# A change to a kernel

A Trainium2 kernel in Tile. Each change is traced through the code before it is run; then its result is given, and at the end why.

## The inputs

From the reference program:

~~~python
D_MODEL = 1024
BATCH = 1
SEQ = 512
DEPTH = 1
D_MIX = D_MODEL
C_CONV = D_MIX // 2
C_POOL = D_MIX - C_CONV
CONV_HEADS = 8
CONV_WIDTH = 31
POOL_WINDOWS = (2, 4, 8, 16)
N_POOL_GROUPS = len(POOL_WINDOWS)
POOL_GROUP = C_POOL // N_POOL_GROUPS
D_IN = 2 * C_CONV + C_POOL
D_FF = ((8 * D_MODEL // 3 + 255) // 256) * 256
RMS_EPS = 1e-6
LN_EPS = 1e-5
DEPTH_2 = 2
CHUNK = 64
Q_BLOCK = 128
N_A_LAYERS = DEPTH_2 // 2
N_B_LAYERS = DEPTH_2 - N_A_LAYERS
HEAD_DIM = 64
FOX_HEADS = D_MODEL // HEAD_DIM
DIFF_HEADS = D_MODEL // (2 * HEAD_DIM)
DIFF_V_DIM = 2 * HEAD_DIM
D_FF_2 = 2816
CONV_WIDTH_2 = 3
ROPE_THETA = 10000.0
RMS_EPS_2 = 1e-5
DN_ALPHA = (2 * DEPTH_2) ** 0.25
DN_BETA = (8 * DEPTH_2) ** -0.25
_drawn_inputs = setup_inputs
def setup_inputs(seed=0):
    out = dict(first_inputs(seed))
    for name, value in second_inputs(seed + 1).items():
        if name != "x":
            out[name + "_2"] = value
    return out
def setup_inputs(seed=0):
    import zlib
    import numpy as np
    out = dict(_drawn_inputs(seed))
    spreads = {}
    factors = {'b_in': 5.846, 'ln_b': 5.491, 'b_subln_g_2': 8.0, 'ffn_conv_b_2': 6.331}
    for name, (base, spread) in spreads.items():
        noise = np.random.default_rng([zlib.crc32(name.encode()), seed]).standard_normal(out[name].shape)
        drawn = base * np.exp(spread * noise) if base else spread * noise
        out[name] = __import__('jax').numpy.asarray(drawn.astype(out[name].dtype))
    for name, factor in factors.items():
        out[name] = (out[name] * factor).astype(out[name].dtype)
    return out
~~~

## The kernel

This version passes the check below. Parts that the changes do not touch are left out, as marked.

~~~python
import math
from contextlib import ExitStack, contextmanager
from functools import partial
from itertools import chain, cycle
import numpy as np
import concourse.bass as bass
import concourse.tile as tile
from concourse import mybir
from concourse._compat import with_exitstack
F32 = mybir.dt.float32
F32R = mybir.dt.float32r
BF16 = mybir.dt.bfloat16
# ... lines 13 to 17 left out
P = 128
S = 512
D = 1024
NT = S // P
KD = D // P
D_FF = 2816
NF = D_FF // P
# ... lines 25 to 27 left out
DIFF_HEADS = 8
# ... lines 29 to 34 left out
LEAD = 4
# ... lines 36 to 51 left out
        self.tiles, self.n = tiles, tiles[0].shape[1]
# ... lines 53 to 57 left out
class Half:
# ... lines 59 to 70 left out
    def mms(self, j, *tiles):
        self.fetch(j)
        for i in tiles:
            if i not in self.ps:
                self.ps[i] = self.net.acc.tile([P, 512], F32, name="ta", tag="acc")
            c = slice(i * P, (i + 1) * P)
            lh, ll = self.ops[j]
            self.net.mm3(self.ps[i], (lh[:, c], ll[:, c]), self.pieces[j], j == 0, j == self.kt - 1)
class Net:
    def __init__(self, ctx, tc, a):
        self.ctx, self.tc, self.nc, self.a = ctx, tc, tc.nc, a
        nc = self.nc
        pool = lambda name, bufs=1, **kw: ctx.enter_context(tc.tile_pool(name=name, bufs=bufs, **kw))
        self.const = pool("const")
        self.big = pool("big")
        self.raw = pool("raw", 2)
        self.wp = pool("wp", 4)
        self.rows = pool("rows", 2)
        self.sm = pool("sm", 4)
        self.dram = pool("dram", 1, space=DRAM)
# ... lines 91 to 93 left out
        self.xt = pool("xt")
        self.new_xt()
        self.ident = self.const.tile([P, P], F32, name="ident")
        self.vec = self.const.tile([P, V_N], F32, name="vec")
        self.mhalf = self.const.tile([P, NT], F32, name="mhalf")
# ... lines 99 to 112 stand in the diff
        return (self.nc.scalar.activation(hi, src, AF.Copy),
                (engine or self.nc.vector).tensor_tensor(lo, src, hi.bitcast(F32), op=ALU.subtract))
    def _sources(self):
        a = self.a
        def packed(w, n):
            for c in range(n):
                yield w[c], 2048
        def ffn(w):
            yield from packed(a[w + "_lead"], LEAD)
            yield from blocks(w)
# ... lines 123 to 137 stand in the diff
                j = 0
                while j < kt:
                    k = order[j]
                    n = min(4, kt - j)
                    yield w[k * P:(k + n) * P, half * 512:half * 512 + 512].rearrange("(k p) c -> p k c", p=P), n * 512
                    j += n
        seq = range(KD)
# ... lines 145 to 208 stand in the diff
            self.loaded += [lambda o=o: ([flat[:, o:o + 1024]], None) for o in range(0, n, 1024)]
            return True
        self.nc.sync.dma_start(out=flat, in_=src[:, :2048])
        two = None
        def begin():
            nonlocal two
            two = self.more.tile([P, 3, 512], F32, name="raw", tag="raw")
            self.nc.sync.dma_start(out=two[:, 0, :], in_=src[:, 2048:])
            return [flat[:, 1024:]], None
        self.nc.gpsimd.dma_start(out=raw[:, 0:4:2, :], in_=raw[:, 1:4:2, :], accum_op=ALU.add)
        def more():
            gp(two[:, 1, :], raw[:, 2, :], raw[:, 1, :], op=ALU.add)
            gp(two[:, 2, :], two[:, 1, :], two[:, 0, :], op=ALU.add)
            return [two[:, 1:3, :].rearrange("p s c -> p (s c)")], None
        self.loaded += [begin, more, lambda: ([flat[:, :1024]], None), lambda: ([two[:, 0, :]], None)]
        return True
    def _convert(self):
        while len(self.loaded) < LOAD_AHEAD and self._load():
            pass
# ... lines 228 to 234 stand in the diff
            for src in parts:
                n = math.prod(src.shape[1:])
# ... lines 237 to 252 stand in the diff
            for i in self.converted[-n]:
                es.enter_context(self.tc.issue_after(i.ins))
            yield
    def piece(self):
        while len(self.ready) < 1 + AHEAD and self._convert():
            pass
        return self.ready.pop(0)
# ... lines 260 to 263 left out
    def rstd(self, var, n, eps, scale=1.0):
        nc = self.nc
        t = self.sm.tile([P, NT], F32, name="rs_t", tag="rs_t")
        nc.vector.tensor_scalar(t[:, :n], var, scale, eps, op0=ALU.mult, op1=ALU.add)
# ... lines 268 to 270 left out
    def to_xt(self, y, i, affine=None):
        nc = self.nc
        for b in range(2):
# ... lines 274 to 281 left out
            last = self.split(self.xh[:, c[0], c[1]], self.xl[:, c[0], c[1]], pt)
# ... lines 283 to 340 left out
        self.nc.scalar.activation(g, b, AF.Copy, scale=ALPHA)
# ... lines 342 to 345 left out
    def turn(self, last=False, n=NT):
# ... lines 347 to 357 left out
    def f_tile(self, ps, piece, t0=0, t1=S):
        wh, wl = piece
# ... lines 360 to 362 left out
    def f_phase(self, chunks, evac, lead=2):
        new = lambda: self.acc.tile([P, S], F32, name="fa", tag="acc")
# ... lines 365 to 372 left out
        for c, tiles in head:
# ... lines 374 to 379 left out
    def sums(self, g, new, tmp, zs):
        A, B = slice(0, 4), slice(4, 8)
        t, u = slice(0, 256), slice(256, 512)
        here = lambda k, q: (self.xh[:, k, q], self.xl[:, k, q])
        gp = self.nc.gpsimd.tensor_tensor
        for x, (k, q) in zip(tmp, ((A, t), (A, u), (B, t), (B, u))):
            h, l = here(k, q)
            gp(x, h.bitcast(F32), l.bitcast(F32), op=ALU.add)
        b11, b12, b21, b22 = tmp
        ops = ((b11, b22, ALU.add), (b11, b12, ALU.add), (b21, b22, ALU.add), (b21, b11, ALU.subtract), (b12, b22, ALU.subtract))
        n, z = len(zs), {}
        def add(m):
            if m < len(ops):
                z[m] = zs[m % n]()
                x, y, op = ops[m]
                gp(z[m], x, y, op=op)
        for m in range(n):
            add(m)
        g.update({2: here(A, t), 5: here(B, u), 1: new(1), 6: new(6), 7: new(7), 4: here(B, t), 3: here(A, u)})
        for m, i in enumerate((1, 6, 7, 4, 3)):
            yield
            self.split(*g[i], z[m])
            add(m + n)
    def fast_chunk(self, g, done, apart):
        nc = self.nc
        w0, w1, w2 = [self.piece() for _ in range(3)]
        part = lambda w, h: tuple(x[:, 512 * h:512 * h + 512] for x in w)
        r1, a22, r3, r4, r2, a11 = part(w0, 0), part(w0, 1), part(w1, 0), part(w1, 1), part(w2, 0), part(w2, 1)
        def product(ps, w, b, first=True, **kw):
# ... lines 409 to 419 left out
        on, kw = dict(first=False, skip_group_check=True), dict(skip_group_check=True)
# ... lines 421 to 425 left out
        with self.tc.high_priority(offset=250):
# ... lines 427 to 429 left out
        with self.tc.high_priority(offset=250):
# ... lines 431 to 447 left out
        for half, tail in enumerate((2, tail)):
# ... lines 449 to 477 left out
    def block1_mix(self, g):
        nc, tc, a = self.nc, self.tc, self.a
        with ExitStack() as es:
# ... lines 481 to 494 left out
            with tc.manual_schedule(engines={mybir.EngineType.PE, mybir.EngineType.Activation, mybir.EngineType.DVE}):
                junk = cva[:, 0:2, :].rearrange("p a b -> p (a b)")
                norm = lambda i: (self.yp.tile([P, D], F32, name="y", tag="y"), self.rms_stat(i, junk))
                scale = lambda i, yr: self.rms_scale(i, g, *yr)
                n0, n1 = norm(0), norm(1)
                scale(0, n0)
                scale(1, n1)
# ... lines 502 to 505 left out
                scale(2, n2)
                self._convert()
                n3 = norm(3)
                self.to_xt(n2[0], 2)
                scale(3, n3)
# ... lines 511 to 516 stand in the diff
            nc.gpsimd.dma_start(out=inv, in_=a["inv"].rearrange("p (g c) -> p g c", c=16))
            wpr = ta()
            nc.gpsimd.dma_start(out=wpr.rearrange("p (g c) -> p g c", c=P), in_=a["w_pool"].rearrange("g p c -> p g c"))
            wph = one.tile([P, 512], F32R, name="wph")
            wpl = one.tile([P, 512], F32R, name="wpl")
            with tc.issue_after(last[0].ins), tc.issue_after(last[1].ins):
                self.split(wph, wpl, wpr)
            w = lambda c, j: self.v(V_WDW + c * TAPS + j)
            tw = [one.tile([P, 4 * TAPS], F32R, name=f"tw{e}") for e in "hl"]
            with tc.issue_after(last[0].ins), tc.issue_after(last[1].ins):
                self.split(*tw, self.v(V_WDW, 4 * TAPS))
            diag = {}
            def diagonals(c):
                dh = tmp.tile([P, NPE[c], P], F32R, name="dh", tag="dh", bufs=1)
                dl = tmp.tile([P, NPE[c], P], F32R, name="dl", tag="dl", bufs=1)
                with tc.issue_after(last[0].ins), tc.issue_after(last[1].ins):
                  for j in range(NPE[c]):
                    q = c * TAPS + j
                    nc.scalar.activation(dh[:, j, :], self.ident, AF.Copy, scale=tw[0].bitcast(F32)[:, q:q + 1])
                    nc.scalar.activation(dl[:, j, :], self.ident, AF.Copy, scale=tw[1].bitcast(F32)[:, q:q + 1])
                diag[c] = dh, dl
            def glu(c, pa, pb):
# ... lines 539 to 541 left out
                nc.vector.scalar_tensor_tensor(u[:, PAD:], pa, self.v(V_BIN + c), sg, op0=ALU.add, op1=ALU.mult)
# ... lines 543 to 547 left out
            def conv(c, u):
                part = tmp.tile([P, S], F32, name="part", tag="part")
# ... lines 550 to 598 left out
            def evac(c, pa, pb):
                c = IN_ORDER[c]
                behind()
                if c < 4:
# ... lines 603 to 605 left out
                    waiting.append(partial(conv_pe, c, uh, ul, *conv(c, u)))
                else:
                    for q, ps in enumerate((pa, pb)):
                        i = 2 * (c - 4) + q
                        with tc.high_priority(offset=400):
                            p = next(ps_)
                            nc.scalar.activation(p[:, 16:], ps, AF.Identity, bias=self.v(V_BIN + 8 + i))
                            waiting.append(partial(pool_pe, *pool_group(i, p)))
            self.f_phase(6, evac, lead=1)
            behind()
            def conv_norm():
                norm = []
                for i in range(NT):
# ... lines 619 to 627 left out
                    nc.vector.tensor_scalar(n, pt, mv[:, 0:1], r, op0=ALU.subtract, op1=ALU.mult)
                    norm.append(n)
                for c in range(4):
# ... lines 631 to 634 left out
                    nc.scalar.activation(z, pt.rearrange("p a b -> p (a b)"), AF.Silu, bias=self.v(V_LNB + c), scale=self.v(V_LNG + c))
                    self.split(*ysel(c), z)
            conv_norm()
            g = self.row(R_FFN)
            def out(i, half, ps):
                x = self.X[:, i, half * 512:(half + 1) * 512]
                nc.vector.tensor_tensor(x, ps, x, op=ALU.add)
                if half:
# ... lines 643 to 648 stand in the diff
            pool, self.fz = (fs.enter_context(self.tc.tile_pool(name=n, bufs=1)) for n in ("sums", "fz"))
            self.f_phase(LEAD, evac)
            rows = lambda r: hT[:, r:r + 2, :].rearrange("p a (b c) -> p (a b) c", c=256)
            tmp = [rows(NF - KD + 2 * i) for i in range(4)]
            zs = [lambda i=i: rows(LEAD + 2 * i) for i in range(5)]
            new = lambda n: tuple(pool.tile([P, 4, 256], F32R, name=f"g{n}{e}") for e in "hl")
            b = {}
            with self.behind(3), self.tc.issue_after(self.powed.ins):
                for _ in self.sums(b, new, tmp, zs):
# ... lines 658 to 663 stand in the diff
                    ps = {}
# ... lines 665 to 685 stand in the diff
        self.hp.append(es.enter_context(self.tc.tile_pool(name="hp", bufs=6, reuse_waits="tile")))
# ... lines 687 to 693 stand in the diff
        def mms(ps, a, ca, b, cb, start, stop, tiles=(0, 1), **kw):
            for i in tiles:
                c, d = slice(256 * ca + i * P, 256 * ca + i * P + P), slice(512 * cb, 512 * cb + 512)
                self.mm3(ps[i], (a[0][:, c], a[1][:, c]), (b[0][:, d], b[1][:, d]), start, stop, **kw)
        def add(i, half, ps, op=ALU.add, begin=False):
            x = self.X[:, i, 512 * half:512 * half + 512]
            if begin:
                first(x, ps, op)
            else:
                TT(x, x, ps, op=op)
        def run(fetch, products, tail, wait=False):
            ops = []
            for g in range(G):
                while len(ops) < min(G, g + 1 + FETCH):
                    ops.append(fetch(len(ops)))
                if g < G - tail:
# ... lines 710 to 716 left out
            for f in products:
                for g in range(G - tail, G):
                    f(g, *ops[g])
                f(None)
        def product(ps, a, ca, b, cb, begin, then):
            kw = {} if begin else on
            def f(g, *ops):
                if g is None:
                    then()
                else:
                    mms(ps, ops[a], ca, ops[b], cb, begin and g == 0, g == G - 1, **kw)
            return f
        def fetch1(g):
            if g + 1 < G:
                self.ahead.append(self.pair(hT, g + 1))
            return *self.ahead.pop(0), self.piece(), self.piece()
        def end1():
            for i in (0, 1):
                add(i, 0, R[i], begin=True)
        def end2():
            for i in (0, 1):
                add(i, 0, W[i])
        def end3():
            for i in (0, 1):
# ... lines 741 to 759 stand in the diff
                done(i)
        self.pinned.enter_context(self.tc.manual_schedule(engines={mybir.EngineType.PE}))
        self.biases()
        run(fetch2, [product(R, 0, 1, 1, 0, False, end5), product(Q, 0, 0, 1, 1, False, end6)], 2)
        ops, tail = {}, 8 if last else 5
        def third(g):
# ... lines 766 to 774 stand in the diff
            mms(R, *third(g), False, False, **on)
        for g in range(G - tail, G):
            third(g)
        if not last:
            self.new_xt()
        for i in (0, 1):
            if self.turns:
                self.turn(n=1)
# ... lines 783 to 789 stand in the diff
        with ExitStack() as es:
            pool = lambda name, bufs=1: es.enter_context(tc.tile_pool(name=name, bufs=bufs))
            hT = pool("hT").tile([P, NF, S], F32, name="hT")
            tmp = pool("fft", 2)
            self.more = pool("more", 2)
            self.hp = [pool("early", 2)]
            def evac(c, pg, pu):
                s = tmp.tile([P, S], F32, name="sg", tag="sg")
# ... lines 798 to 803 stand in the diff
                self.turns.append(partial(self.to_xt, self.X[:, i, :], i))
            self.down(es, hT, lambda x, ps, op: nc.vector.tensor_tensor(x, x, ps, op=op), done)
    def residual(self, g, b, n):
        nc = self.nc
        def out(i, half, ps):
            x = self.X[:, i, half * 512:(half + 1) * 512]
            nc.vector.scalar_tensor_tensor(x, x, ALPHA, ps, op0=ALU.mult, op1=ALU.add)
            if half:
                self.ln_xt(i, g, b, n)
        return out
    def conv_ffn(self, layer, last):
        nc, tc, a = self.nc, self.tc, self.a
        with ExitStack() as es:
            pool = lambda name, bufs=1: es.enter_context(tc.tile_pool(name=name, bufs=bufs))
            hT = pool("hT").tile([P, NF, S], F32, name="hT")
# ... lines 819 to 821 left out
            def tapped(m, ps, t):
                w = lambda j: self.v(V_CW + (layer * 44 + m) * 3 + j)
                nc.scalar.activation(t, ps, AF.Identity, bias=self.v(V_CB + layer * 44 + m), scale=w(2))
                nc.vector.scalar_tensor_tensor(t[:, 1:], ps[:, :S - 1], w(1), t[:, 1:], op0=ALU.mult, op1=ALU.add)
                nc.vector.scalar_tensor_tensor(t[:, 2:], ps[:, :S - 2], w(0), t[:, 2:], op0=ALU.mult, op1=ALU.add)
                return t
            def evac(c, pg, pv):
                g = tapped(c, pg, hT[:, c, :])
                v = tapped(NF + c, pv, tmp.tile([P, S], F32, name="tv", tag="tv"))
# ... lines 831 to 836 stand in the diff
            if last:
                self.pinned.close()
    def scores_mask(self, pool, name):
        nc = self.nc
# ... lines 841 to 847 left out
    def projections(self, done):
        for m in range(len(done)):
            piece = self.piece()
            ps = self.acc.tile([P, S], F32, name="pj", tag="acc")
            for k in range(KD):
                c = slice(k * P, (k + 1) * P)
                self.mm3(ps, (piece[0][:, c], piece[1][:, c]), (self.xh[:, k, :], self.xl[:, k, :]), k == 0, k == KD - 1)
                if k == KD - 1:
                    done[m](m // 2, ps)
                yield
    def fast_projections(self, done, g):
        for m in range(8):
            yield from self.fast_chunk(g, lambda e, ps: done[e](m, ps), False)
# ... lines 861 to 868 left out
    def places(self, pool):
        t = {}
        def new(n):
            if n == 1:
                return tuple(pool.tile([P, 4, 256], F32R, name=f"g{n}{e}") for e in "hl")
            if not t:
                t[0] = self.big.tile([P, 4, 4, 256], F32R, name="g67", tag="X")
            return tuple(t[0][:, 2 * (n - 6) + e] for e in range(2))
        return new
    def paired(self, pool, src, scale=1.0, query=False, bufs=2):
# ... lines 879 to 897 left out
    def fox(self):
        nc, tc, a = self.nc, self.tc, self.a
        with ExitStack() as es:
            pool = lambda name, bufs=1: es.enter_context(tc.tile_pool(name=name, bufs=bufs))
            self.more = pool("more")
            one = pool("fox")
            two = pool("fox2", 2)
# ... lines 905 to 908 left out
            def v_out(i, half, ps):
                src = ps.rearrange("p (j e d) -> p j e d", e=2, d=64)
                dst = va[:, 4 * half:4 * half + 4, i]
                hi, lo = dst[:, :, 0:4:3, :], dst[:, :, 1:3, :]
                self.split(hi, lo, src)
            self.fz = two
            sums, g = None, {}
            def lhs_v(k, half):
                nonlocal sums
                if k == 4 and not half:
                    self.spill()
                    f32 = lambda tag, c: two.tile([P, c], F32, name="sum", tag=tag)[:, :1024].rearrange("p (a b) -> p a b", b=256)
                    sums = self.sums(g, self.places(one), [f32(tag, 1024) for tag in ("qh", "qh", "kh", "kh")], [partial(f32, "p", 1280)] * 2)
                    next(sums)
                elif half and k in (1, 3, 5):
                    with self.behind(1):
# ... lines 925 to 930 stand in the diff
            wfl = one.tile([P, P], F32R, name="wfl")
            self.split(wfh, wfl, wf)
            H = FOX_HEADS
            ps = self.wk.tile([P, S], F32, name="pf", tag="wk")
            for k in range(KD):
                c = slice(k * H, (k + 1) * H)
                self.mm3(ps[:H, :], (wfh[:, c], wfl[:, c]), (self.xh[:, k, :], self.xl[:, k, :]), k == 0, k == KD - 1)
            z = two.tile([H, S], F32, name="fz", tag="o")
            nc.scalar.activation(z, ps[:H, :], AF.Identity, bias=self.vec[:H, V_BF:V_BF + 1])
            e = two.tile([H, S], F32, name="fe", tag="o")
            nc.vector.scalar_tensor_tensor(e, z, -1.0, z, op0=ALU.mult, op1=ALU.max)
            nc.scalar.activation(e, e, AF.Exp, scale=-1.0)
            nc.scalar.activation(e, e, AF.Ln, bias=1.0)
            nc.vector.tensor_scalar(z, z, 0.0, None, op0=ALU.min)
            nc.vector.tensor_tensor_scan(z, z, e, 0.0, op0=ALU.add, op1=ALU.subtract)
            cd = self.dram.tile([H, S], F32, name="cd")
            nc.gpsimd.dma_start(out=cd, in_=z)
            for _ in sums:
                pass
            qs, ks, cbs = {}, {}, {}
            def q_done(j, ps):
                qs[j] = self.paired(two, ps, -0.125, True, bufs=2)
            def k_done(j, ps):
                ks[j] = self.paired(two, ps, bufs=2)
# ... lines 955 to 974 left out
            def turn(p):
                for blocks, off in groups:
# ... lines 977 to 980 left out
                    n = len(blocks) * P
                    self.split(pT[:, 0, off:off + n], pT[:, 1, off:off + n], t[:, :n])
            cols = ((0, 0, 512), (128, 512, 384), (256, 1152, 256), (256, 896, 256))
            def values(u):
# ... lines 985 to 990 left out
                if e == 0:
                    o_[j] = two.tile([P, S], F32, name="o", tag="o")
                o = o_[j]
                r, q = slice(64 * e, 64 * e + 64), slice(64 - 64 * e, 128 - 64 * e)
                nc.scalar.activation(o[r, :], po[q, :], AF.Copy)
                nc.vector.tensor_tensor(o[r, :], po[r, :], o[r, :], op=ALU.add)
                if e == 1:
                    vj = va[:, j].rearrange("p a b c -> p (a b c)")
                    self.split(vj[:, :S], vj[:, S:], o)
            steps = self.fast_projections([q_done, k_done], g)
            go = lambda n: [next(steps, None) for _ in range(n)]
            go(56)
            self.low = nc.gpsimd
# ... lines 1004 to 1009 stand in the diff
                    values(u - 1)
                go(3)
                turn(p)
                go(7)
# ... lines 1014 to 1017 left out
            def lhs(k, half):
# ... lines 1019 to 1021 left out
            self.t_phase(KD, lhs, self.residual(g, b, 0), pin=True)
    def diff(self):
        nc, tc, a = self.nc, self.tc, self.a
        with ExitStack() as es:
            pool = lambda name, bufs=1: es.enter_context(tc.tile_pool(name=name, bufs=bufs))
            one = pool("diff")
            two = pool("diff2", 2)
# ... lines 1029 to 1036 left out
            nc.vector.tensor_tensor(ld, lp[:, 0:4:2, :], lp[:, 1:4:2, :], op=ALU.mult)
            ls = one.tile([P, 2], F32, name="ls")
            nc.vector.tensor_reduce(ls, ld, axis=AX.X, op=ALU.add)
            nc.scalar.activation(ls, ls, AF.Exp)
            nlam = one.tile([P, 1], F32, name="lam")
            nc.vector.tensor_tensor(nlam, ls[:, 1:2], ls[:, 0:1], op=ALU.subtract)
            nc.vector.tensor_scalar(nlam, nlam, LAMBDA_INIT, None, op0=ALU.subtract)
            sub = one.tile([P, 1], F32, name="sub")
            nc.vector.tensor_scalar(sub, self.v(V_SUB), 1.0 - LAMBDA_INIT, None, op0=ALU.mult)
            def v_out(i, half, ps):
                nc.scalar.activation(vt[:, i, half * 512:(half + 1) * 512], ps, AF.Copy)
            def rope(ps):
                z = two.tile([P, S], F32, name="z", tag="z")
                nc.scalar.activation(z, ps, AF.Copy)
                zs = two.tile([P, S], F32, name="zs", tag="zs")
                for h in range(4):
                    o = (h ^ 1) * 32
                    nc.sync.dma_start(out=zs[h * 32:h * 32 + 32, :], in_=z[o:o + 32, :])
                nc.vector.tensor_tensor(zs, zs, cs[:, 1, :], op=ALU.mult)
                nc.vector.tensor_tensor(z, z, cs[:, 0, :], op=ALU.mult)
                nc.vector.tensor_tensor(z, z, zs, op=ALU.add)
# ... lines 1058 to 1063 stand in the diff
            def k_done(h, ps):
                ks[h] = self.paired(two, rope(ps), bufs=3)
            def scores(h, qb):
                n = (qb + 1) * P
                ex, su = [], []
                for e in range(2):
# ... lines 1070 to 1072 left out
                    p = two.tile([P, S], F32, name="p", tag=f"p{e}", bufs=2 if e else 3)
                    sm = self.sm.tile([P, 1], F32, name="se", tag="se")
                    nc.scalar.activation(p[:, :n], sc[:, :n], AF.Exp, bias=nm, accum_out=sm)
                    ex.append(p)
                    su.append(sm)
# ... lines 1078 to 1082 left out
                nc.vector.scalar_tensor_tensor(r, su[0], nlam, r, op0=ALU.mult, op1=ALU.mult)
                nc.vector.scalar_tensor_tensor(ex[0][:, :n], ex[1][:, :n], r, ex[0][:, :n], op0=ALU.mult, op1=ALU.add)
                return ex[0]
            def turn(qb, p):
# ... lines 1087 to 1090 left out
                at = two.tile([P, S], F32, name="at", tag="at", bufs=3)
# ... lines 1092 to 1103 left out
                on = two.tile([P, NT, P], F32, name="on", tag="on", bufs=1)
                nc.vector.tensor_tensor(on, po, rs.unsqueeze(2).to_broadcast([P, NT, P]), op=ALU.mult)
                return on
            def finish(h, on):
# ... lines 1108 to 1110 left out
                nc.scalar.activation(oT[:, h, :], t, AF.Copy, scale=sub)
            def lhs(k, half):
                self.split(self.xh[:, k, :], self.xl[:, k, :], oT[:, k, :])
                return self.xh[:, k, :], self.xl[:, k, :]
            out = Half(self, KD, partial(lhs, half=0))
            def begin():
                while out.done < EARLY:
                    if out.done < finished[0]:
                        for i in (0, 1):
                            out.mms(out.done, i)
                            yield
                        out.done += 1
                    else:
                        yield
            finished = [0]
            self.low = nc.gpsimd
            steps = chain(self.projections([q_done, k_done] * 8), begin())
            go = lambda n: [next(steps, None) for _ in range(n)]
            go(40)
            units = [(h, qb) for h in range(DIFF_HEADS) for qb in range(NT)]
            N = len(units)
            p, at, po, on = {}, {}, {}, {}
# ... lines 1133 to 1138 stand in the diff
                go(1)
                if n < N:
                    at[n] = turn(units[n][1], p.pop(n))
                go(1)
                m = n - 1
                if 0 <= m < N:
                    h, qb = units[m]
                    if qb == 0:
                        po[h] = self.acc.tile([P, NT, P], F32, name="po", tag="acc")
                    values(h, qb, at.pop(m), po[h])
                    if qb == NT - 1:
                        on[m] = h, normed(h, po.pop(h))
                go(1)
                if m - 2 in on:
                    finish(*on.pop(m - 2))
# ... lines 1154 to 1156 left out
            def lhs1(k, half):
                return self.xh[:, k, :], self.xl[:, k, :]
            g, b = self.row(R_AG + 1), self.row(R_AB + 1)
            self.t_phase(KD, lhs1, self.residual(g, b, 2), pin=True, begun=out)
# ... lines 1161 to 1174 left out
def tile_net(ctx: ExitStack, tc: tile.TileContext, a: dict):
# ... lines 1176 to 1181 left out
    n.conv_ffn(1, True)
def _pack(w, cols):
    c = w[:, np.asarray(cols)].reshape(KD, P, -1, 2, P)
    return np.ascontiguousarray(c.transpose(2, 1, 3, 0, 4)).reshape(-1, P, 2 * D)
# ... lines 1186 to 1191 stand in the diff
    v = v.reshape(v.shape[:-1] + (-1, P))
    return np.moveaxis(v, -1, 0)
def layout(i):
    f = np.float32
    z = {k: np.ascontiguousarray(v) for k, v in i.items()}
    a = {}
    a["x"] = z["x"].reshape(S, D)
    pairs = [(c * P, 512 + c * P) for c in range(4)] + [(1024 + c * P, 1024 + (c + 1) * P) for c in (0, 2)]
    a["w_in"] = _pack(z["w_in"][0], _tiles(*[o for c in IN_ORDER for o in pairs[c]]))
    a["w_pool"] = z["w_pool"][0]
    a["w_out"] = z["w_out"][0]
    gu = np.concatenate([z["w_gate"][0], z["w_up"][0]], axis=1)
    pairs = _tiles(*[o for c in range(NF) for o in (c * P, D_FF + c * P)])
# ... lines 1205 to 1217 stand in the diff
        for base in (0, D):
            for e in range(2):
                cols.append(base + e * 512 + h * 64 + np.arange(64))
    a["w_dqk"] = _pack(np.concatenate([bq, kv[:, :D]], axis=1), np.concatenate(cols))
    a["w_kv_v"] = np.ascontiguousarray(kv[:, D:])
    a["b_w_out_2"] = z["b_w_out_2"][0]
    a["b_lambda_2"] = z["b_lambda_2"][0].reshape(1, 4, 64)
    bf = np.zeros((P, 1), f)
    bf[:FOX_HEADS, 0] = z["a_b_f_2"][0]
    vec = [
        _per_part(z["b_in"][0]), _per_part(z["b_dw"][0]), _per_part(z["ln_g"][0]), _per_part(z["ln_b"][0]), _per_part(z["s_pool"][0]),
        _per_part(z["w_dw"][0]).transpose(0, 2, 1).reshape(P, -1),
        _per_part(z["ffn_conv_w_2"]).transpose(0, 1, 3, 2).reshape(P, -1),
        _per_part(z["ffn_conv_b_2"]).reshape(P, -1),
        z["b_subln_g_2"][0].reshape(P, 1), bf,
        *[_per_part(z[k][l]) for n, l in (("attn", 0), ("ffn", 0), ("attn", 1)) for k in (f"ln_{n}_g_2", f"ln_{n}_b_2")],
    ]
    a["vec"] = np.ascontiguousarray(np.concatenate(vec, axis=1))
    a["rows"] = np.ascontiguousarray(np.stack([
        z["g_mix"][0], z["g_ffn"][0], z["g_final"], *z["ln_attn_g_2"], *z["ln_attn_b_2"], *z["ln_ffn_g_2"], *z["ln_ffn_b_2"]]))
    a["ident"] = np.eye(P, dtype=f)
    n = np.arange(P)
    a["mask_fox"] = np.where(n[None, :] <= n[:, None], 0.0, BIG).astype(f)
    a["mask_diff"] = np.where(n[None, :] < (n[:, None] // 64 + 1) * 64, 0.0, -BIG).astype(f)
    a["inv"] = np.tile(np.concatenate([f(1.0) / np.minimum(np.arange(16) + 1, w).astype(f) for w in WINDOWS]), (P, 1)).astype(f)
# ... lines 1243 to 1261 left out
~~~

## The check

Each version is built for the chip and then run in the instruction-level simulator with its race detector on. The run must end, and the outputs must be finite and agree with the reference within bounds. A version can fail by a data race, a semaphore race, a deadlock, NaN or inf, wrong values, a read of memory that it has not written, or a refusal by the build. The simulator fills memory that was never written with NaN and refuses most reads of bytes that still belong to an earlier tile. Tile gives a tile its slot at its first write; tiles of one tag take their slots in the order in which the code first writes them, while other ready work may be reordered; a deadlock over slots is found when the kernel is built. The race detector takes semaphore waits and drains, with what follows from them, as order. Queue order serves between TensorE's matmuls and transposes, except in the row-tile case below; on another engine it does not order a compute instruction's write after an earlier compute instruction's read, whatever the distance. It also counts as data races, when nothing orders them, two engines on one PSUM bank and 32-partition quadrant, reads included; two matmuls from different row tiles of one tiling mode into one bank and quadrant; and two Pool instructions in which different Q7 cores both read or both write the same 16 partitions, the cores being counted from each operand's start partition. A wait on an engine's compute instruction covers its earlier compute instructions. Most reads of SBUF or PSUM bytes last written under another tensor's name are refused, padding included.

## Change 1, to the kernel above

~~~diff
--- before.py
+++ after.py
@@ -99,14 +99,29 @@
         nc.vector.memset(self.mhalf, -0.5)
         self.sources, self.loaded, self.ready = self._sources(), [], []
         self.later, self.turns, self.pinned, self.converted = [], [], ExitStack(), []
-        self.firsts = self.units = -1
-        self.seconds = 0
+        self.units = -1
+        self.mixes, self.steps = {}, []
         self.boost, self.lacks, self.low = BOOST, None, None
     def new_xt(self):
         self.xh, self.xl = (Rows([self.xt.tile([P, KD // 2, S], F32R, name=f"x{n}{i}", tag=f"x{n}{i}") for i in range(2)]) for n in "hl")
-    def new_holds(self):
-        t = [self.xt.tile([P, KD // 2, S], F32, name=f"hold{n}", tag=n) for n in ("xh1", "xl1", "xh0")]
-        self.hold = lambda g, n=1: t[(g - 1) % 11 // 4][:, (g - 1) % 11 % 4:(g - 1) % 11 % 4 + n, :]
+    def mixed(self, n):
+        w = self.a["narrow"][n]
+        b11, b21, b12, b22 = (w[i] for i in range(4))
+        L = NF // 2 * 512
+        t = self.dram.tile([4, P, L], F32, name=f"mixed{n}", tag=f"mixed{n}")
+        t1, t4, t2, t3 = (t[i] for i in range(4))
+        self.mixes[n] = w, t
+        def begin():
+            for d, b in ((t1, b12), (t3, b22), (t2, b22), (t4, b21)):
+                self.nc.scalar.dma_start(out=d, in_=b)
+        def add(*pairs):
+            for d, b in pairs:
+                for o in range(0, L, L // 4):
+                    c = slice(o, o + L // 4)
+                    self.nc.gpsimd.dma_start(out=d[:, c], in_=b[:, c], accum_op=ALU.add)
+        self.steps = [begin, partial(add, (t1, b11), (t3, b12)), partial(add, (t2, t1)), partial(add, (t4, t2))]
+    def mix(self):
+        self.steps.pop(0)()
     def v(self, col, n=1):
         return self.vec[:, col:col + n]
     def split(self, hi, lo, src, engine=None):
@@ -123,15 +138,19 @@
         def blocks(w):
             for c in range(a[w].shape[0]):
                 yield a[w][c], 0
-        def halves(w):
-            for g in range(NF // 2):
-                yield w[2 * g * P:(2 * g + 2) * P].rearrange("(k p) c -> p k c", p=P), "first"
-            blocks = w.rearrange("(g k p) c -> p g k c", k=2, p=P)
-            yield blocks[:, 0], "begin"
-            for g in range(1, NF // 2, 2):
-                yield blocks[:, g:g + 2], "second"
-            for g in range(-1, NF // 2, 2):
-                yield range(max(g, 0), g + 2), "third"
+        def halves(n):
+            G = NF // 2
+            assert not self.steps
+            b, t = self.mixes[n]
+            of = lambda x, g, m: x[:, g * 512:(g + m) * 512].rearrange("p (m c) -> p m c", c=512)
+            for g in range(G):
+                yield [(slice(0, 2), b[0:2, :, g * 512:g * 512 + 512].rearrange("s p c -> p s c")),
+                       (slice(2, 4), t[0:2, :, g * 512:g * 512 + 512].rearrange("s p c -> p s c"))], 4
+            for g in range(0, G, 2):
+                m = min(2, G - g)
+                yield [(slice(0, 2 * m, 2), of(t[2], g, m)), (slice(1, 2 * m, 2), of(b[3], g, m))], 2 * m
+            for g, m in ((0, 1), (1, 4), (5, 4), (9, 2)):
+                yield [(slice(0, m), of(t[3], g, m))], m
         def rows(w, order):
             kt = len(order)
             for half in range(2):
@@ -145,64 +164,33 @@
         yield from packed(a["w_in"], 6)
         yield from rows(a["w_out"], MIX_ORDER)
         yield from ffn("w_ffn")
-        yield from halves(a["w_down"])
+        yield from halves(0)
         yield from rows(a["w_v"], seq)
         yield from blocks("w_qk")
         yield from rows(a["a_w_out_2"], seq)
         yield from ffn("w_conv0")
-        yield from halves(a["ffn_w_out_2"][0])
+        yield from halves(1)
         yield from rows(a["w_kv_v"], seq)
         yield from packed(a["w_dqk"], 8)
         yield from rows(a["b_w_out_2"], seq)
         yield from ffn("w_conv1")
-        yield from halves(a["ffn_w_out_2"][1])
+        yield from halves(2)
     def _load(self):
         src, n = next(self.sources, (None, 0))
         if src is None:
             return False
-        if n == "third":
-            self.loaded.append(lambda: ([self.hold(src[0], len(src)).rearrange("p a b -> p (a b)")], None))
-            return True
         new = lambda pool: pool.tile([P, 4, 512], F32, name="raw", tag="raw")
-        if n in ("first", "begin", "second"):
+        if isinstance(src, list):
             self.units += 1
             raw = new((self.raw, self.more)[self.units % 2])
-        else:
-            raw = new(self.raw)
+            for at, part in src:
+                self.nc.sync.dma_start(out=raw[:, at], in_=part)
+            flat = raw.rearrange("p s c -> p (s c)")
+            self.loaded += [lambda o=o: ([flat[:, o:min(o + 1024, 512 * n)]], None) for o in range(0, 512 * n, 1024)]
+            return True
+        raw = new(self.raw)
         flat = raw.rearrange("p s c -> p (s c)")
-        gp, sub = self.nc.gpsimd.tensor_tensor, dict(op=ALU.subtract)
-        if n == "first":
-            self.nc.sync.dma_start(out=raw.rearrange("p (k s) c -> p k (s c)", k=2), in_=src)
-            g = self.firsts = (self.firsts + 1) % (NF // 2)
-            def sums():
-                t2 = self.hold(g)[:, 0] if g else raw[:, 3]
-                with self.summing(g):
-                    gp(raw[:, 1], raw[:, 1], raw[:, 0], **sub)
-                    gp(t2, raw[:, 3], raw[:, 1], **sub)
-                    self.summed = gp(raw[:, 3], t2, raw[:, 2], **sub)
-                return [raw[:, 1:4:2]], None
-            self.loaded += [lambda: ([raw[:, 0:4:2]], None), sums]
-            return True
-        if n == "begin":
-            self.nc.sync.dma_start(out=raw[:, 0:2].rearrange("p a b -> p (a b)"), in_=src[:, 0])
-            self.nc.sync.dma_start(out=raw[:, 2], in_=src[:, 1, 512:])
-            def begin():
-                t2 = self.hold(0)[:, 0]
-                gp(t2, raw[:, 1], raw[:, 0], **sub)
-                gp(t2, raw[:, 2], t2, **sub)
-                return [t2, raw[:, 2]], lambda: gp(t2, t2, raw[:, 0], **sub)
-            self.loaded.append(begin)
-            return True
-        if n == "second":
-            self.nc.sync.dma_start(out=raw[:, 0:4:2], in_=src[:, :, 0, :512])
-            self.nc.sync.dma_start(out=raw[:, 1:4:2], in_=src[:, :, 1, 512:])
-            for e in range(2):
-                g = self.seconds = self.seconds % (NF // 2 - 1) + 1
-                def two(g=g, e=e):
-                    t2 = self.hold(g)[:, 0]
-                    return [t2, raw[:, 2 * e + 1]], lambda: gp(t2, t2, raw[:, 2 * e], **sub)
-                self.loaded.append(two)
-            return True
+        gp = self.nc.gpsimd.tensor_tensor
         if n:
             dst = flat[:, :n] if len(src.shape) == 2 else raw[:, :n // 512, :]
             self.nc.sync.dma_start(out=dst, in_=src)
@@ -228,7 +216,7 @@
         if not self.loaded:
             return False
         with self.tc.high_priority(offset=self.boost):
-            parts, then = self.loaded.pop(0)()
+            parts, _ = self.loaded.pop(0)()
             wh = self.wp.tile([P, 1024], F32R, name="wh", tag="wh")
             wl = self.wp.tile([P, 1024], F32R, name="wl", tag="wl")
             o = 0
@@ -237,16 +225,8 @@
                 dst = [w[:, o:o + n] if len(src.shape) == 2 else w[:, o:o + n].rearrange("p (a b) -> p a b", b=src.shape[2]) for w in (wh, wl)]
                 self.converted.append(self.split(*dst, src, self.low))
                 o += n
-            if then:
-                then()
         self.ready.append((wh, wl))
         return True
-    @contextmanager
-    def summing(self, g=1):
-        with ExitStack() as es:
-            if g:
-                es.enter_context(self.tc.issue_after(self.summed.ins))
-            yield
     @contextmanager
     def behind(self, n):
         with ExitStack() as es:
@@ -511,6 +491,8 @@
                 last = self.to_xt(n3[0], 3)
                 self._convert()
                 self._convert()
+            self.mixed(0)
+            self.mix()
             yp = [one.tile([P, 4, S], F32R, name=f"yp{j}") for j in range(2)]
             ysel = lambda k: (self.xh[:, k, :], self.xl[:, k, :]) if k < 4 else (yp[0][:, k - 4, :], yp[1][:, k - 4, :])
             inv = one.tile([P, 4, 16], F32, name="inv")
@@ -643,6 +625,7 @@
                     y = self.yp.tile([P, D], F32, name="y", tag="y")
                     self.rms(i, g, y)
                     self.turns.append(partial(self.to_xt, y, i))
+            self.mix()
             self.t_phase(KD, lambda k, half: ysel(k), out, order=MIX_ORDER, tail=8, pin=True)
     def wide(self, hT, evac):
         with ExitStack() as fs:
@@ -658,6 +641,8 @@
                     pass
             with self.tc.manual_schedule(engines={mybir.EngineType.PE}):
                 for c in range(LEAD, NF):
+                    if self.steps and c in (LEAD + 1, LEAD + 5):
+                        self.mix()
                     if c == NF - 1:
                         self.operands = 0
                         self.ahead = [self.pair(hT, 0)]
@@ -665,21 +650,25 @@
                     for _ in self.fast_chunk(b, ps.__setitem__, True):
                         pass
                     evac(c, ps[0], ps[1])
-    def operand(self, src):
+    def operand(self, src, negative=False):
         self.operands += 1
         hp = self.hp[0 if self.operands % 8 in (1, 2) else 1]
         h = hp.tile([P, S], F32R, name="hh", tag="hh")
         l = hp.tile([P, S], F32R, name="hl", tag="hl")
         w = math.prod(src.shape[1:])
         view = lambda x: x[:, :w] if len(src.shape) == 2 else x[:, :w].rearrange("p (a b) -> p a b", b=256)
-        _, last = self.split(view(h), view(l), src)
+        if negative:
+            self.nc.scalar.activation(view(h), src, AF.Copy, scale=-1.0)
+            last = self.nc.vector.scalar_tensor_tensor(view(l), src, -1.0, view(h).bitcast(F32), op0=ALU.mult, op1=ALU.subtract)
+        else:
+            _, last = self.split(view(h), view(l), src)
         if 4 < self.operands <= 4 + NT:
             self.gains(last)
         return h, l
     def pair(self, hT, g):
         a1, a2 = hT[:, 2 * g, :], hT[:, 2 * g + 1, :]
         with self.behind(3):
-            self.nc.vector.tensor_tensor(a1[:, 256:], a1[:, 256:], a2[:, 256:], op=ALU.add)
+            self.nc.vector.tensor_tensor(a1[:, 256:], a1[:, 256:], a2[:, 256:], op=ALU.subtract)
         return self.operand(a1), self.operand(a2)
     def down(self, es, hT, first, done, last=False):
         nc, G = self.nc, NF // 2
@@ -687,7 +676,6 @@
         t, u = slice(0, 256), slice(256, 512)
         TT = nc.vector.tensor_tensor
         bank = lambda pool, tag: [pool.tile([P, 512], F32, name="dn", tag=tag) for _ in range(2)]
-        self.new_holds()
         R, W, Q, V = bank(self.wk, "wk"), bank(self.wk, "wk"), bank(self.acc, "acc"), bank(self.acc, "acc")
         on = dict(skip_group_check=True)
         operand = self.operand
@@ -741,19 +729,18 @@
                 add(2 + i, 1, Q[i], begin=True)
         def end4():
             for i in (0, 1):
-                add(2 + i, 0, V[i], ALU.subtract, True)
+                add(2 + i, 0, V[i], begin=True)
         self.boost = 0
         run(fetch1, [product(R, 0, 0, 2, 0, True, end1), product(Q, 0, 1, 3, 0, True, end3),
                      product(W, 1, 0, 2, 1, True, end2), product(V, 1, 1, 3, 1, True, end4)], 1, True)
         def fetch2(g):
             a1, a2 = hT[:, 2 * g, :], hT[:, 2 * g + 1, :]
             TT(a1[:, u], a1[:, u], a1[:, t], op=ALU.subtract)
-            with self.summing():
-                nc.gpsimd.tensor_tensor(a1[:, t], a2[:, t], a1[:, u], op=ALU.subtract)
+            nc.gpsimd.tensor_tensor(a1[:, t], a2[:, t], a1[:, u], op=ALU.add)
             return operand(a1), self.piece()
         def end5():
             for i in (0, 1):
-                add(i, 1, R[i], begin=True)
+                add(i, 1, R[i], ALU.subtract, True)
         def end6():
             for i in (0, 1):
                 add(i, 1, Q[i])
@@ -766,9 +753,8 @@
             if g not in ops:
                 m = 2 if g else 1
                 s2, s3 = hT[:, 2 * g:2 * g + 2 * m:2, u], hT[:, 2 * g + 1:2 * g + 2 * m:2, u]
-                with self.summing():
-                    nc.gpsimd.tensor_tensor(s3, s3, s2, op=ALU.subtract)
-                x, w = operand(s3), self.piece()
+                nc.gpsimd.tensor_tensor(s3, s3, s2, op=ALU.add)
+                x, w = operand(s3, True), self.piece()
                 ops.update({g + e: (x, e, w, e) for e in range(m)})
             return ops[g]
         for g in range(G - tail):
@@ -783,7 +769,7 @@
             for g in range(G - tail, G):
                 mms(R, *ops[g], False, g == G - 1, (i,), **on)
             for half in (0, 1):
-                add(2 + i, half, R[i])
+                add(2 + i, half, R[i], (ALU.add, ALU.subtract)[half])
             done(2 + i)
     def block1_ffn(self):
         nc, tc, a = self.nc, self.tc, self.a
@@ -798,6 +784,8 @@
                 nc.scalar.activation(s, pg, AF.Silu)
                 nc.vector.tensor_tensor(hT[:, c, :], pu, s, op=ALU.mult)
             self.wide(hT, evac)
+            self.mixed(1)
+            self.mix()
             g = self.row(R_FINAL)
             def done(i):
                 self.rms(i, g, self.X[:, i, :], self.rows.tile([P, D], F32, name="row", tag="row"))
@@ -831,6 +819,9 @@
                 nc.scalar.activation(g, g, AF.Silu)
                 nc.gpsimd.tensor_tensor(g, g, v, op=ALU.mult)
             self.wide(hT, evac)
+            if not last:
+                self.mixed(2)
+                self.mix()
             g, b = self.row(R_FG + layer), self.row(R_FB + layer)
             done = partial(self.ln_last, g=g, b=b) if last else partial(self.ln_xt, g=g, b=b, n=1)
             self.down(es, hT, lambda x, ps, op: nc.vector.scalar_tensor_tensor(x, x, ALPHA, ps, op0=ALU.mult, op1=op), done, last)
@@ -925,6 +916,7 @@
                         next(sums)
                 return self.xh[:, k, :], self.xl[:, k, :]
             self.t_phase(KD, lhs_v, v_out, tail=2, head=4)
+            self.mix()
             wf = one.tile([P, P], F32, name="wf")
             nc.gpsimd.dma_start(out=wf, in_=a["w_f"])
             wfh = one.tile([P, P], F32R, name="wfh")
@@ -1004,6 +996,8 @@
             go(16)
             p = scores(0)
             for u in range(16):
+                if u in (4, 8):
+                    self.mix()
                 nxt = scores(u + 1) if u < 15 else None
                 go(4)
                 if u:
@@ -1058,6 +1052,7 @@
                 return z
             self.t_phase(KD, lambda k, half: (self.xh[:, k, :], self.xl[:, k, :]), v_out, tail=2, head=4)
             self.rest(self.turned[1])
+            self.mix()
             qs, ks, ri = {}, {}, {}
             def q_done(h, ps):
                 qs[h] = self.paired(two, rope(ps), 0.125, True, bufs=3)
@@ -1133,6 +1128,8 @@
             for n in range(2):
                 p[n] = scores(*units[n])
             for n in range(N + 1 + 2 + 1):
+                if n in (8, 16):
+                    self.mix()
                 go(1)
                 if n + 2 < N:
                     p[n + 2] = scores(*units[n + 2])
@@ -1186,6 +1183,9 @@
 def _blocks(w):
     b = w.reshape(-1, P, 4, 512)[:, :, [2, 0, 2, 3, 1], :]
     return np.ascontiguousarray(b).reshape(-1, P, 5 * 512)
+def _quarters(w):
+    b = w.reshape(NF // 2, 2, P, 2, 512).transpose(3, 1, 2, 0, 4)
+    return np.ascontiguousarray(b).reshape(4, P, NF // 2 * 512)
 def _tiles(*starts):
     return np.concatenate([np.arange(s, s + P) for s in starts])
 def _per_part(v):
@@ -1205,13 +1205,12 @@
     for name, w in (("w_ffn", gu), ("w_conv0", z["ffn_w_in_2"][0]), ("w_conv1", z["ffn_w_in_2"][1])):
         w = _pack(w, pairs)
         a[name + "_lead"], a[name] = w[:LEAD], _blocks(w[LEAD:])
-    a["w_down"] = z["w_down"][0]
+    a["narrow"] = np.stack([_quarters(w) for w in (z["w_down"][0], *z["ffn_w_out_2"])])
     aw = z["a_w_in_2"][0]
     a["w_qk"] = _blocks(_pack(aw, _tiles(*[o for c in range(8) for o in (c * P, D + c * P)])))
     a["w_v"] = np.ascontiguousarray(aw[:, 2 * D:3 * D])
     a["w_f"] = np.ascontiguousarray(aw[:, 3 * D:].reshape(KD, P, FOX_HEADS).transpose(1, 0, 2)).reshape(P, P)
     a["a_w_out_2"] = z["a_w_out_2"][0]
-    a["ffn_w_out_2"] = z["ffn_w_out_2"]
     kv, bq = z["kv_w_2"], z["b_w_q_2"][0]
     cols = []
     for h in range(DIFF_HEADS):
~~~

### Trace

1. The hunks, in order.
- `__init__`: drops `firsts` and `seconds`, adds `mixes` and `steps`.
- `new_holds` gives way to `mixed`/`mix`: DRAM tile `mixed{n}` [4, 128, 5632] fp32, four copies on the ACT queue, accumulating DMAs on GpSimd.
- `halves(n)` yields lists of (slot slice, DRAM source) from `narrow[n]` and `mixed{n}`.
- `_sources` calls `halves(0..2)`.
- `_load` gets one list branch for "first", "begin", "second" and "third"; tag `raw` in pools `raw` and `more`.
- `_convert` drops `then`; `summing` goes.
- `block1_mix`: `mixed(0)` and two `mix()`. `wide`: `mix()` at c = 5, 9.
- `operand` gains `negative`; signs change in `pair`, `end4`, `fetch2`, `end5`, `third` and the last `add`.
- `down` drops `new_holds()`.
- `mixed(1)` and `mixed(2)` follow `wide`; `fox` and `diff` get three `mix()` each.
- Host: `_quarters`, `narrow`.

2. Host layout. `reshape(11, 2, P, 2, 512).transpose(3, 1, 2, 0, 4)` gives [column half, k, P, g, c]. Index 0 is (half 0, k 0), 1 is (half 0, k 1), 2 is (half 1, k 0), 3 is (half 1, k 1). The unpacking `b11, b21, b12, b22` matches. The old raw slots were 0 = b11, 1 = b12, 2 = b21, 3 = b22.

3. Step counts. Does any `mix()` pop an empty list? For n = 0: begin in `block1_mix`, step 2 before `t_phase`, steps 3 and 4 in `wide` at c = 5 and 9. For n = 1: begin after `wide`, one in `fox` after `t_phase`, then u = 4 and 8. For n = 2: begin in `conv_ffn(0)`, one in `diff`, then n = 8 and 16. Each list has four pops. In the later `wide` calls `steps` is empty and `if self.steps` skips. `assert not self.steps` runs when prefetch reaches `halves`; for n = 0 each chunk yields four entries, so at c = 9 twelve chunks of `blocks` remain, and for n = 1, 2 an `ffn` lies between. `LOAD_AHEAD` and `AHEAD` are left out.

4. Values of the DRAM sums. After begin: t1 = b12, t3 = b22, t2 = b22, t4 = b21. Step 2: t1 = b11+b12, t3 = b12+b22. Step 3: t2 = b11+b12+b22. Step 4: t4 = b11+b12+b21+b22. The tile order is t[0] = t1, t[1] = t4, t[2] = t2, t[3] = t3. Every byte is written by a begin copy under the name `mixed{n}` before an accumulate reads it.

5. Engines and shapes. The Trainium skill, DMA: Bandwidth & Descriptors, gives accumulation to the GpSimd queue only, which `add` uses, and warns that an accumulate beside another access of the same bytes loses writes unless it waits for the earlier DMA. Chunks are 5632/4 = 1408 columns at o = 0, 1408, 2816, 4224, disjoint and each named once. 1408 is below the 2048 elements that the same page gives as the limit of the inline adder. The begin copy of t2 and the accumulate into t2 touch one pool tile, so Tile draws the write-after-write edge; step 3 reading t1 after step 2 is a read-after-write on that tile. No critical section surrounds them. The tags `mixed0..2` are distinct, and `bufs=1` causes no slot wait for these DRAM tiles. The whole-row copies move 22,528 bytes per row over 128 rows, few descriptors.

6. Piece counts. Phase 1: n = 4 gives offsets 0 and 1024, pieces (b11|b21) and (t1|t4), two per g, 22 in all, as `fetch1` takes. Phase 2: g = 0 has m = 2, slots 0,2 = t2 and 1,3 = b22, two pieces (t2|b22); g = 10 has m = 1, slots 0 and 1, n = 2, one piece. The total is 11. Phase 3: the old ranges were [0], [1,2], up to [9,10], six pieces. The new ones: (0,1) gives 512 columns; (1,4) gives [1,2], [3,4]; (5,4) gives [5,6], [7,8]; (9,2) gives [9,10]. Six again, and each piece reads only slots its DMA wrote.

7. Algebra of `down`. Let A11 = a1[t], A12 = a2[t], A21 = a1[u], A22 = a2[u]. `pair` makes S1 = A21−A22.
- Phase 1: R = A11 b11, W = A12 b21, Q = S1 t1, V = A22 t4. C11 = R+W, correct. C22 gets +Q, C21 gets +V.
- `fetch2`: S2 = A21−A22−A11 in a1[u]; a1[t] = A12+S2 = S4. `product(R, 0, 1, 1, 0, False)` makes R = A11b11 + S2 t2 = (A21−A22)(b11+b12+b22) − A11b12 − A11b22. `end5` gives C12 −= R, and Q += S4 b22.
- Q = (A21−A22)(b11+b12+b22) + A12b22 − A11b22. The printed `add(i, 1, Q[i])` gives C12 = Q − R = A11b12 + A12b22, correct.
- `third`: s3 = A22+S2 = A21−A11, negated to A11−A21, times t3 = b12+b22. R becomes A21b11 − A22(b11+b12+b22).
- Half 0 adds: C21 = V + R = A21b11 + A22b21, correct.
- Half 1 subtracts: C22 = S1 t1 − R = A21b12 + A22b22, correct.
The rest of `end6` is left out. In `first`, `x*ALPHA - ps` keeps the operand order that the subtraction needs.

8. The `negative` path. h = −src on ScalarE as F32R; l = (src × −1) − h, the remainder of −src. For g = 1, src is [P, 2, 256] and `view` rearranges 512 columns with b = 256; for g = 0 it is [P, 1, 256]. Both SBUF inputs start at partition 0. The output dtype and engines are those of `split`, and `last` is set on both branches.

9. Slots. Can `raw` or `more` deadlock? Units per `halves` were 11+1+5 = 17 and are now 11+6+4 = 21, both odd. Each raw tile is freed by its splits, which wait for `wp` slots freed by matmuls on earlier pieces. The one extension: the fox FFN's last units could be loaded into `self.more`, which belongs to the FFN's `ExitStack`; all are converted inside `down`, before it closes. The first unit that goes to `more` uses whichever `more` is current, set before `wide`. Loads share the SP queue, and those waiting on `mixed` wait only on ACT and GpSimd DMAs traced earlier. No cycle appears in the printed lines.

10. Removed waits. `summing` only chained GpSimd sums by issue order, and `self.summed` has no remaining printed reader. `fetch2` and `third` on GpSimd start all operands at partition 0, so each core keeps its own 16 partitions, and Tile orders them on `hT`. With `new_holds` gone, `new_xt()` takes the `xt` slots straight from the old `xh`/`xl`, after their readers. SBUF use does not grow. The `mix()` calls inside `manual_schedule(engines={PE})` issue on GpSimd, outside the pinned set; `mixed(0)` stands after the block that pins Activation.

11. Precision. Sums replace differences; the weight sums stay fp32 and of similar size, and are split into high and low parts afterwards, so the error should stay of the same order.

12. Weighing. Counts, shapes and signs all close. The riskiest new access is the chain of accumulating DMAs on `mixed{n}` and the SP loads that read it; it is closed by `t = self.dram.tile(...)`, which puts it under Tile's dependency tracking, and by `assert not self.steps`, which keeps the reads traced after the last sum. A refusal of the DRAM-to-DRAM accumulate or of a strided load remains possible but does not follow from the printed lines. The version is expected to pass.

Verdict before the run: it passes the check (chance of passing: 77 in 100).

### Result

The version passed the check.

## Why change 1 passed

A near version deadlocked:

~~~text
DeadlockException: Deadlock detected!
Tile wh_18268 (needed by I-18270, InstActivation from kernel.py::128) is waiting for a slot of tag 'wh' (without tag= or offset=, a tile's tag is its name) of pool 'wp' (bufs=4); all of that tag's slots are held by wh_18156, wh_18223, wh_18244, wh_18259.
If the tiles on a line above must be live at the same time, raise bufs= for their tag or give some of them another tag.
  line 1258, in kernel: with tile.TileContext(nc, schedule_with_timeline_sim=False) as tc:
~~~

From that version to this one:

~~~diff
--- before.py
+++ after.py
@@ -150,6 +150,5 @@
                 m = min(2, G - g)
                 yield [(slice(0, 2 * m, 2), of(t[2], g, m)), (slice(1, 2 * m, 2), of(b[3], g, m))], 2 * m
-            for g in range(0, G, 4):
-                m = min(4, G - g)
+            for g, m in ((0, 1), (1, 4), (5, 4), (9, 2)):
                 yield [(slice(0, m), of(t[3], g, m))], m
         def rows(w, order):
@@ -753,5 +752,5 @@
         def third(g):
             if g not in ops:
-                m = min(2, G - g)
+                m = 2 if g else 1
                 s2, s3 = hT[:, 2 * g:2 * g + 2 * m:2, u], hT[:, 2 * g + 1:2 * g + 2 * m:2, u]
                 nc.gpsimd.tensor_tensor(s3, s3, s2, op=ALU.add)
~~~

The tightest place is the last phase of `down`, where the weight pieces for `third` share the four `wh` slots of `pool("wp", 4)`. With `tail = 8 if last else 5` and G = 11, the last FFN's tail covers g = 3..10. The tail matmuls run all g for i = 0 and then all g for i = 1, with PE pinned by `manual_schedule`, so every piece that serves a tail g is live at once.

This version groups by `m = 2 if g else 1` and loads `((0, 1), (1, 4), (5, 4), (9, 2))`. The pieces are [0], [1,2], [3,4], [5,6], [7,8], [9,10]. The tail takes four of them, exactly `bufs=4`.

The near version used `m = min(2, G - g)` with loads in steps of 4: [0,1], [2,3], [4,5], [6,7], [8,9], [10]. The tail takes five. Piece [2,3] is freed only after i = 1, g = 3, which PE issues after i = 0, g = 10, and that matmul needs the fifth piece. The message shows wh_18268 waiting on four held slots; it is likely piece [10] of the last FFN. With `tail` 5 both groupings need three.

The rule, from the code and the message: tiles of a tag that must be live together cannot outnumber `bufs`. The build found the cycle, so no program resulted.

The trace in hindsight. Step 6 came closest: it matched the six phase-3 pieces to the old ranges, which preserves the tail. No step counted the four tail pieces against `bufs=4`; step 9 said only that `wp` slots are freed by earlier matmuls, and step 12 ranked the accumulating DMAs as riskiest. Step 9's "The one extension: the fox FFN's last units" is too narrow: phase-3 units 17, 19, then 39, 41, then 59, 61 go to `self.more`, so all three FFNs do this. Step 3 rested on left-out `LOAD_AHEAD` and `AHEAD`, step 9 on `more` in `conv_ffn`. Step 7's "The rest of `end6` is left out" is false: the only line after `add(i, 1, Q[i])` is the printed `done(i)`. Step 3 counts twelve chunks at c = 9, but `mix()` runs before chunk 9, so thirteen (c = 9..21) have not yet run. The result settles that the build accepts the DRAM-to-DRAM accumulate and the strided loads; the chip is not run.

To carry over. When a change regroups how weight pieces are loaded for a loop whose tail reuses every piece in a second pass under a pinned engine order, count the pieces that the tail spans for each value of `tail` and compare with the tag's `bufs`.
